# A change to a kernel

A Trainium2 kernel in raw Bass. Each change is traced through the code before it is run; then its result is given, and at the end why.

## The inputs

From the reference program:

~~~python
D_MODEL = 1024
BATCH = 1
SEQ = 1024
DEPTH = 1
HEAD_DIM = 64
N_HEADS_A = 8
WIDTH_A = N_HEADS_A * HEAD_DIM
DILATED_PATTERNS = ((128, 1), (512, 4), (2048, 16))
N_HEADS_B = 4
DIFF_DIM = HEAD_DIM
DIFF_V_DIM = 2 * DIFF_DIM
WIDTH_B = N_HEADS_B * DIFF_V_DIM
MIX_WIDTH = WIDTH_A + WIDTH_B
IN_PROJ_COLS = 3 * WIDTH_A + 3 * WIDTH_B
ROPE_THETA = 500000.0
ROT_DIM = HEAD_DIM // 4
BLOCK = 128
NORM_EPS = 1e-6
ATTN_SCALE = 1.0 / math.sqrt(HEAD_DIM)
PEER_HEADS = 8
N_KEYS = 128
N_EXPERTS = N_KEYS * N_KEYS
KEY_DIM = 128
PEER_TOPK = 16
TOKEN_CHUNK = 128
kernel_name = "hybrid_dilated_diffattn_peer"
_drawn_inputs = setup_inputs
def setup_inputs(seed: int = 0) -> dict:
    key = jax.random.key(seed)
    ks = jax.random.split(key, 19)
    f32 = jnp.float32
    L = DEPTH
    def nrm(k, shape, scale):
        return jax.random.normal(k, shape, f32) * scale
    def gain(k, shape):
        return 1.0 + 0.02 * jax.random.normal(k, shape, f32)
    return {
        "x": jax.random.normal(ks[0], (BATCH, SEQ, D_MODEL), f32),
        "attn_norm_g": gain(ks[1], (L, D_MODEL)),
        "w_in": nrm(ks[2], (L, D_MODEL, IN_PROJ_COLS), D_MODEL ** -0.5),
        "q_norm_a": gain(ks[3], (L, HEAD_DIM)),
        "k_norm_a": gain(ks[4], (L, HEAD_DIM)),
        "out_norm_a": gain(ks[5], (L, WIDTH_A)),
        "q_norm_b": gain(ks[6], (L, DIFF_DIM)),
        "k_norm_b": gain(ks[7], (L, DIFF_DIM)),
        "lambda_q1": nrm(ks[8], (L, DIFF_DIM), 0.1),
        "lambda_k1": nrm(ks[9], (L, DIFF_DIM), 0.1),
        "lambda_q2": nrm(ks[10], (L, DIFF_DIM), 0.1),
        "lambda_k2": nrm(ks[11], (L, DIFF_DIM), 0.1),
        "out_norm_b": gain(ks[12], (L, WIDTH_B)),
        "w_out": nrm(ks[13], (L, MIX_WIDTH, D_MODEL), MIX_WIDTH ** -0.5),
        "ffn_norm_g": gain(ks[14], (L, D_MODEL)),
        "w_peer_q": nrm(ks[15], (L, D_MODEL, PEER_HEADS * 2 * KEY_DIM), D_MODEL ** -0.5),
        "peer_sub_keys": nrm(ks[16], (L, PEER_HEADS, 2, N_KEYS, KEY_DIM), KEY_DIM ** -0.5),
        "peer_u": nrm(ks[17], (L, N_EXPERTS, D_MODEL), D_MODEL ** -0.5),
        "peer_v": nrm(ks[18], (L, N_EXPERTS, D_MODEL), (PEER_HEADS * PEER_TOPK) ** -0.5),
    }
def setup_inputs(seed=0):
    import zlib
    import numpy as np
    out = dict(_drawn_inputs(seed))
    spreads = {}
    factors = {'q_norm_a': 4.501,
     'k_norm_a': 5.583,
     'out_norm_a': 16.509,
     'q_norm_b': 5.618,
     'k_norm_b': 6.036,
     'lambda_k1': 8.0,
     'lambda_q2': 8.0,
     'out_norm_b': 21.368,
     'ffn_norm_g': 30.651}
    for name, (base, spread) in spreads.items():
        noise = np.random.default_rng([zlib.crc32(name.encode()), seed]).standard_normal(out[name].shape)
        drawn = base * np.exp(spread * noise) if base else spread * noise
        out[name] = __import__('jax').numpy.asarray(drawn.astype(out[name].dtype))
    for name, factor in factors.items():
        out[name] = (out[name] * factor).astype(out[name].dtype)
    return out
~~~

## The kernel

This version passes the check below. Parts that the changes do not touch are left out, as marked.

~~~python
import math
from contextlib import ExitStack
import numpy as np
import concourse.bass as bass
from concourse import mybir
F32 = mybir.dt.float32
U32 = mybir.dt.uint32
BF16 = mybir.dt.bfloat16
ALU = mybir.AluOpType
ACT = mybir.ActivationFunctionType
AX_X = mybir.AxisListType.X
P = 128
SEQ, D = 1024, 1024
TILES = SEQ // P
KC = D // P
HD = 64
HEADS_A, HEADS_B = 8, 4
MAPS = HEADS_A + 2 * HEADS_B
PATTERNS = ((128, 1), (512, 4), (2048, 16))
COLS = 512
ROT = HD // 4
HALF = ROT // 2
SCALE = 1.0 / math.sqrt(HD)
EPS = 1e-6
LAM_INIT = 0.8 - 0.6 * math.exp(0.0)
PH, NK, TOPK = 8, 128, 16
PICKS = PH * TOPK
NEG = -1e30
MASK_W = 2 * SEQ - P
SLOTS = 64
LAG = 24
ROWS_STEP = 38
OFFSET = 5
ROWS_AT = ROWS_STEP + OFFSET
STRETCHED = 4
LAST_STAGE = TILES
NARROW = 3
IN_PSUM = 2
GROUPS = PICKS // TOPK
RU, RV = 5, 6
RW = 4
RD = 6
PAIR = 2
TOKS = P // PAIR
CUT = 256
PIECES = D // CUT
PRE_SLOTS = 18
EARLY = 3
Q_CHUNKS, K_CHUNKS, V_CHUNKS = (0, 1, 6, 7), (2, 3, 8, 9), (4, 5, 10, 11)
EARLY_ORDER = Q_CHUNKS + K_CHUNKS + V_CHUNKS
LATE_ORDER = V_CHUNKS[0:2] + Q_CHUNKS + V_CHUNKS[2:4] + K_CHUNKS
LOAD_CHUNKS = EARLY_ORDER + EARLY_ORDER + LATE_ORDER
TILE_GROUPS = ((0,), (1, 2), (3, 4, 5, 6, 7))
SLOTS_0 = tuple(OFFSET + s for s in (17, 18, 24, 25, 31, 32, 33, 35, 36, 38, 39, 41, 42, 44, 45, 47, 48, 50, 51, 53, 54, 55, 56, 57))
SLOTS_12 = tuple(range(OFFSET, OFFSET + 60, 2))
X_PLACES = ((-1, 0), (-1, 12), (-1, 13), (0, 63), (1, 0), (1, 1), (1, 2), (1, 3))
RX, RY = 5, 3
def lin(e, s):
    return e * SLOTS + s if e >= 0 else s - PRE_SLOTS
def slot_of(t, k):
    return k + (min(k // 2, OFFSET) if t >= STRETCHED else OFFSET)
class Unit:
    def __init__(self, n, tile, chunk, load, place):
        self.n, self.tile, self.chunk, self.load, self.place = n, tile, chunk, load, place
        self.is_v = chunk in V_CHUNKS
        self.is_q = chunk in Q_CHUNKS
        self.part = (V_CHUNKS if self.is_v else Q_CHUNKS if self.is_q else K_CHUNKS).index(chunk)
        self.gain = 2 * (self.part // 2) + (0 if self.is_q else 1)
        e, s = place
        self.slot = lin(e, s)
        if e < 0:
            self.bank = (("acc", 0), ("acc", 1), ("O", 0))[n % 3]
        elif e == 0 and s < OFFSET + 30:
            self.bank = "acc", n % 2
        elif e == 0:
            self.bank = "O", 0
        elif s < OFFSET + 20:
            self.bank = ("S", "T")[(s - OFFSET) // 2 % 2], 1
        else:
            self.bank = "O", 0
def list_units():
    places = [(-1, s) for s in range(3, 15)] + [(0, s) for s in SLOTS_0] + [(e, s) for e in (1, 2) for s in SLOTS_12]
    units = []
    for load, chunk in enumerate(LOAD_CHUNKS):
        for tile in TILE_GROUPS[load // len(EARLY_ORDER)]:
            units.append(Unit(len(units), tile, chunk, load, places[len(units)]))
    turned = stored = 0
    for u in units:
        u.before = max((o.n for o in units[:u.n] if o.bank == u.bank), default=None)
        u.turn = u.store = None
        if not u.is_v:
            u.turn, turned = turned, turned + 1
        if u.is_q and u.tile:
            u.store, stored = stored, stored + 1
        u.first = all(o.load != u.load for o in units[:u.n])
        u.last = all(o.load != u.load for o in units[u.n + 1:])
    return units
UNITS = list_units()
UNIT_AT = {u.slot: u for u in UNITS}
LOADS = len(LOAD_CHUNKS)
MID_LOAD = len(EARLY_ORDER)
LATE_LOAD = min(u.load for u in UNITS if u.tile >= EARLY)
LATE_UNIT = min(u.n for u in UNITS if u.tile >= EARLY)
LAST_OF_LOAD = {u.load: u for u in UNITS if u.last}
TURNS = sum(not u.is_v for u in UNITS)
def rows_at(e, s):
    return divmod(max(lin(e, s) + SLOTS - ROWS_AT, 0), SLOTS)
MOVE_PICK = PICKS * IN_PSUM + 2 * (SLOTS + OFFSET + 1 - ROWS_AT)
def step_at(t, s):
    for k in range(SLOTS - OFFSET):
        if slot_of(t, k) == s:
            return k
    return None
def x_at(e, s, back):
    found = [t for t, place in enumerate(X_PLACES) if lin(*place) == lin(e, s) - back]
    return found[0] if found else None
def unit_at(e, s, back):
    return UNIT_AT.get(lin(e, s) - back)
def turns_of(tile):
    return 1 + max(u.turn for u in UNITS if u.tile == tile and not u.is_v)
def stores_of(tile):
    return 1 + max(u.store for u in UNITS if u.tile == tile and u.is_q)
def products_of(tile):
    return 1 + max(u.n for u in UNITS if u.tile == tile)
W_OUT_CHUNKS = KC
def w_chunks(t):
    return 2 * PH + (W_OUT_CHUNKS if t < EARLY else 0)
def w_first(t):
    return sum(w_chunks(i) for i in range(t))
def w_place(t, i):
    if t < EARLY:
        if i < W_OUT_CHUNKS:
            return lin(t, slot_of(t, 21 + i // 2))
        i -= W_OUT_CHUNKS
    return lin(t, slot_of(t, 27 + 6 * (i // 4) + i % 4))
W_LIST = [(t, i) for t in range(TILES) for i in range(w_chunks(t))]
class Signal:
    def __init__(self, sem, per_tile, unit=1):
        self.sem, self.per_tile, self.unit = sem, per_tile, unit
    def at(self, tile, k):
        return tile * (self.per_tile * self.unit) + k * self.unit
class Chain:
    def __init__(self, eng, sem):
        self.eng, self.sem, self.k = eng, sem, 0
    def __call__(self, ins):
        self.k += 1
        ins.then_inc(self.sem, 1)
        self.eng.wait_ge(self.sem, self.k)
def hybrid_layer(nc, x, attn_norm_g, w_in, q_norm_a, k_norm_a, out_norm_a, q_norm_b, k_norm_b,
# ... lines 150 to 153 left out
    with ctx:
        def sb(name, shape, dt=F32):
            return ctx.enter_context(nc.sbuf_tensor(name, shape, dt))
        def sem(name):
            return ctx.enter_context(nc.semaphore(name))
        def signal(name, per_tile, unit=1):
            return Signal(sem(name), per_tile, unit)
        q_dram = nc.dram_tensor("q_scratch", [TILES, P, KC * P], F32, kind="Internal").ap()
        ident = sb("ident", [P, P])
        KT = sb("KT", [P, KC, SEQ])
        V = sb("V", [P, TILES, D])
# ... lines 165 to 168 left out
        BIG = 34624
        big = sb("big", [P, BIG])
        at = [0]
        def carve(cols):
            at[0] += cols
            assert at[0] <= BIG
            return big[:, at[0] - cols:at[0]]
# ... lines 176 to 183 left out
        S = carve(2 * SEQ).rearrange("p (b n) -> p b n", b=2)
        turned = carve(KC * P).rearrange("p (k n) -> p k n", k=KC)
        QT_flat = carve(KC * P)
        QT = QT_flat.rearrange("p (k n) -> p k n", k=KC)
# ... lines 188 to 231 left out
        LATE_MASK = SEQ - EARLY * P
# ... lines 233 to 237 left out
        def xnT(t):
            return xnT_late[:, t - EARLY] if t >= EARLY else KT[:, :, (5 + t) * P:(6 + t) * P]
        cut = S[:, 0, 0:2 * NK]
# ... lines 241 to 244 left out
        psum = ctx.enter_context(nc.psum_tensor("psum", [P, 8, COLS], F32))
# ... lines 246 to 249 left out
        def keys_bank(half):
            return psum[:, 2 - 2 * half:4 - 2 * half, :].rearrange("p b (k n) -> p (b k) n", n=P)
        def unit_bank(u):
            return pO_a if u.bank[0] == "O" else {"S": pS, "acc": pAcc, "T": pT}[u.bank[0]][:, u.bank[1], :]
        def score_bank(t, c):
            return pS[:, 0, 0:min(reach(t) - c * COLS, COLS)] if t >= NARROW else pS_row[:, 0:reach(t)]
        def out_bank(t, n):
            return pO_a if t >= NARROW and n else pS[:, n, :]
        def key_bank(t, h):
            return pO_a if t >= NARROW and h % 2 else pS[:, h % 2, :]
# ... lines 260 to 339 left out
        def stages():
            for e in range(-1, LAST_STAGE + 1):
                yield e, e if 0 <= e < TILES else None
        def slots(e):
            return range(PRE_SLOTS if e < 0 else SLOTS if e < LAST_STAGE else ROWS_AT + LAG // 2 + 1)
        def u_tile(re):
            return re - 1 if 1 <= re <= TILES else None
        def v_pick(e, p):
            g = (e - 1) * PICKS + p - LAG
            return g if 0 <= g < SEQ else None
        def u_pick(p):
            return p // TOPK * TOPK + p % PAIR * (TOPK // PAIR) + p % TOPK // PAIR
        def half_rows(c):
            return slice(c * TOKS, (c + 1) * TOKS)
        def rows(ap, t):
            return ap[bass.ds(t * P, P), :]
        def col(vec, k):
            return vec.rearrange("(k p) -> p k", k=k)
        def reach(t):
            return (t + 1) * P
        def parts(t):
            return -(-reach(t) // COLS) if t >= NARROW else 1
        def part(t, m, c):
            return sum(MAPS * parts(i) for i in range(t)) + m * parts(t) + c
        def buffers_b(b):
            return b % 2, 1 - b % 2
        def wait_out(eng, t):
            if t < EARLY:
                eng.wait_ge(w_used, w_first(t) + W_OUT_CHUNKS)
            else:
                eng.wait_ge(out_ready, t - EARLY + 1)
        row = lambda z: z.rearrange("(a n) -> a n", a=1)
        @block.sync
        def _(sp):
            stored = [0, 0]
            def load_x(t):
                if t == EARLY:
                    sp.wait_ge(keys_turned, 2)
                if t == 5:
                    sp.wait_ge(lam_step, 4)
                sp.dma_start(V[:, t, :], rows(x, t)).then_inc(x_in[t], 16)
            def load_w_in(l):
                chunk = LOAD_CHUNKS[l]
                if l >= RX:
                    sp.wait_ge(proj_ready, LAST_OF_LOAD[l - RX].n + 1)
                sp.dma_start(w_in_ring[:, l % RX], w_in[:, chunk * CUT:(chunk + 1) * CUT].rearrange("(k p) n -> p k n", p=P))\
                  .then_inc(w_in_in[l % RX], 16)
            def load_w_mid(l):
                chunk, r = LOAD_CHUNKS[l], (l - MID_LOAD) % RY
                if l >= MID_LOAD + RY:
                    sp.wait_ge(proj_ready, LAST_OF_LOAD[l - RY].n + 1)
                sp.dma_start(w_in_mid[:, r], w_in[:, chunk * CUT:(chunk + 1) * CUT].rearrange("(k p) n -> p k n", p=P))\
                  .then_inc(w_mid_in[r], 16)
            def load_w_late(l, kq):
                chunk = LOAD_CHUNKS[l]
                if l == LATE_LOAD:
                    sp.wait_ge(proj_ready, LATE_UNIT)
                elif kq < 3:
                    sp.wait_ge(late_used, 3 * (l - 1 - LATE_LOAD) + kq + 1)
                else:
                    sp.wait_ge(proj_ready, LAST_OF_LOAD[l - 1].n + 1)
                sp.dma_start(w_in_late[:, 2 * kq:2 * kq + 2],
                             w_in[2 * kq * P:2 * (kq + 1) * P, chunk * CUT:(chunk + 1) * CUT]
                             .rearrange("(k p) n -> p k n", p=P)).then_inc(w_late_in[kq], 16)
            def load_w(m):
                t, i = W_LIST[m]
                if m >= RW:
                    sp.wait_ge(w_used, m - RW + 1)
                if t < EARLY and i < W_OUT_CHUNKS:
                    sp.dma_start(w_flat[:, m % RW], w_out[i * P:(i + 1) * P, :]).then_inc(w_loaded[m % RW], 16)
                else:
                    j, kp = divmod(i - (W_OUT_CHUNKS if t < EARLY else 0), 4)
                    sp.dma_start(w_ring[:, m % RW], w_peer_q[2 * kp * P:2 * (kp + 1) * P, j * COLS:(j + 1) * COLS]
                                 .rearrange("(k p) n -> p k n", p=P)).then_inc(w_loaded[m % RW], 16)
            def store_q(u):
                sp.wait_ge(turn_kept, u.turn + 1)
                sp.dma_start(q_dram[u.tile, :, 2 * u.part * P:2 * (u.part + 1) * P],
                             q_stage[:, u.store % 2].rearrange("p k n -> p (k n)")).then_inc(q_stored[u.store % 2], 16)
                stored[u.store % 2] += 1
            def load_qt(t):
                for r in range(2):
                    sp.wait_ge(q_stored[r], 16 * stored[r])
                sp.wait_ge(s_ready, part(t, 0, 0))
                if t > NARROW:
                    sp.wait_ge(o_normed.sem, o_normed.at(t - 1, 1))
                sp.wait_ge(h_added.sem, h_added.at(t - 1, 1))
                sp.dma_start(QT, q_dram[t]).then_inc(qt_loaded.sem, 16)
            def load_x2(t):
                if t >= 2:
                    sp.wait_ge(y_stored.sem, y_stored.at(t - 2, 1))
                sp.dma_start(hn[:, t % 2, :], rows(x, t)).then_inc(x2_loaded.sem, 16)
            def load_late_rest():
                sp.wait_ge(proj_kept, len(UNITS))
                sp.wait_ge(turn_kept, TURNS)
                sp.dma_start(mask_a[:, 0:LATE_MASK], c_mask_a[:, 0:LATE_MASK]).then_inc(masks_late, 16)
                sp.dma_start(mask_b[:, 0:LATE_MASK], c_mask_b[:, 0:LATE_MASK]).then_inc(masks_late, 16)
                for r in range(2):
                    sp.wait_ge(q_stored[r], 16 * stored[r])
                sp.dma_start(w_out_sb, w_out.rearrange("(k p) n -> p k n", p=P)).then_inc(w_out_in, 16)
            load_x(0)
            sp.dma_start(key_raw, peer_sub_keys.rearrange("h c k d -> k (h c) d")).then_inc(keys_in, 16)
            for l in range(RX):
                load_w_in(l)
            load_x(1)
            load_x(2)
            sp.dma_start(mask_a[:, LATE_MASK:SEQ], c_mask_a[:, LATE_MASK:SEQ]).then_inc(consts_b, 16)
            sp.dma_start(mask_b[:, LATE_MASK:SEQ], c_mask_b[:, LATE_MASK:SEQ]).then_inc(consts_b, 16)
            sp.dma_start(gain_f[:, :], col(ffn_norm_g, KC), allow_slow_non_contiguous=True).then_inc(consts_b, 16)
            sp.dma_start(iota, c_iota).then_inc(consts_b, 16)
            sp.dma_start(gain_o[:, 0:KC // 2], col(out_norm_a, KC // 2), allow_slow_non_contiguous=True).then_inc(consts_b, 16)
            sp.dma_start(gain_o[:, KC // 2:KC], col(out_norm_b, KC // 2), allow_slow_non_contiguous=True).then_inc(consts_b, 16)
            for e, tf in stages():
                for s in slots(e):
                    re, r = rows_at(e, s)
                    ty = re - 2
                    if e < 0 and s == 8:
                        for l in range(MID_LOAD, MID_LOAD + RY):
                            load_w_mid(l)
                    if e == 0 and s == 0:
                        for m in range(RW):
                            load_w(m)
                        load_x2(0)
                    if e == 0 and s == 45:
                        for t in range(EARLY, TILES):
                            load_x(t)
                    if e == 1 and s == 1:
                        for kq in range(4):
                            load_w_late(LATE_LOAD, kq)
                    u = unit_at(e, s, 3)
                    if u and u.store is not None:
                        store_q(u)
                    u = unit_at(e, s, 0)
                    if u and u.last and u.load + RX < MID_LOAD:
                        load_w_in(u.load + RX)
                    if u and u.last and MID_LOAD <= u.load and u.load + RY < LATE_LOAD:
                        load_w_mid(u.load + RY)
                    if u and u.last and u.load >= LATE_LOAD and u.load + 1 < LOADS:
                        for kq in range(4):
                            load_w_late(u.load + 1, kq)
                    for m in range(RW, len(W_LIST)):
                        if w_place(*W_LIST[m - RW]) == lin(e, s):
                            load_w(m)
                    if e == EARLY and s == 3:
                        load_late_rest()
                    if ty >= 0 and r == LAG // 2:
                        sp.wait_ge(y_ready.sem, y_ready.at(ty, 1))
                        sp.dma_start(rows(out, ty), hn[:, ty % 2, :]).then_inc(y_stored.sem, 16)
                    if e >= 1 and tf is not None and s == LAG // 2 + 2:
                        load_x2(tf)
                    if tf is not None and tf + 1 < TILES and s == ROWS_AT + LAG // 2 + 2:
                        load_qt(tf + 1)
            sp.wait_ge(y_stored.sem, y_stored.at(TILES - 1, 1))
        @block.gpsimd
        def _(pool):
            def gather_u(g):
                t, p = divmod(g, PICKS)
                if g == 0:
                    pool.wait_ge(proj_ready, LAST_OF_LOAD[MID_LOAD - 1].n + 1)
                if p % TOPK == 0:
                    pool.wait_ge(idx_ready.sem, idx_ready.at(t, p // TOPK + 1))
                if g >= RU:
                    pool.wait_ge(u_used.sem, g - RU + 1)
                nc.gpsimd.indirect_dma_start(
                    out=u_ring[:, g % RU, :], out_offset=None, in_=peer_u,
                    in_offset=bass.IndirectOffsetOnAxis(ap=idx[:, t % 2, u_pick(p):u_pick(p) + 1], axis=0))\
                    .then_inc(u_loaded[g % RU], 16)
            def gather_v(g):
                t, p = divmod(g, PICKS)
                q, c = divmod(p, PAIR)
                if g >= RV:
                    pool.wait_ge(v_used.sem, g - RV + 1)
                nc.gpsimd.indirect_dma_start(
                    out=v_ring[:, g % RV, :], out_offset=None, in_=peer_v,
                    in_offset=bass.IndirectOffsetOnAxis(ap=idx_v[:, t % 2, c, q:q + 1], axis=0))\
                    .then_inc(v_loaded[g % RV], 16)
            for g in range(SEQ + LAG):
                if g < SEQ:
                    gather_u(g)
                if g >= LAG:
                    gather_v(g - LAG)
        @block.tensor
        def _(pe):
            def turn_x(t):
                if t == 0:
                    pe.wait_ge(ident_in, 16)
                pe.wait_ge(xn_ready, t + 1)
                if t:
                    pe.wait_ge(xnT_ready, t)
                if t == EARLY:
                    pe.wait_ge(qp_kept.sem, qp_kept.at(0, PH // 2))
                for k in range(KC):
                    last = nc.tensor.transpose(pT8[:, k, :], V[:, t, k * P:(k + 1) * P], ident[:, :])
                last.then_inc(xn_turned, 1)
            def turn_keys(half):
                if half == 0:
                    pe.wait_ge(ident_in, 16)
                    pe.wait_ge(keys_in, 16)
                for g in range(PH):
                    last = nc.tensor.transpose(keys_bank(half)[:, g, :], key_raw[:, half * PH + g, :], ident[:, :])
                last.then_inc(keys_turned, 1)
            def project(u):
# ... lines 541 to 543 left out
                if u.first and mid:
                    pe.wait_ge(w_mid_in[(u.load - MID_LOAD) % RY], 16 * ((u.load - MID_LOAD) // RY + 1))
                elif u.first and not late:
                    pe.wait_ge(w_in_in[u.load % RX], 16 * (u.load // RX + 1))
                if u.bank == ("O", 0) and u.place[0] < 0:
                    pe.wait_ge(keys_kept, 2)
                if u.before is not None:
                    pe.wait_ge(proj_kept, u.before + 1)
                if u.bank[0] == "S":
# ... lines 553 to 578 left out
            def bank_free(e, k, *banks):
                s = slot_of(e, k)
                done = [u.n for u in UNITS if u.bank in banks and u.slot < lin(e, s)]
                if done:
                    pe.wait_ge(proj_kept, max(done) + 1)
                turns = [u.turn for u in UNITS if not u.is_v and u.slot + 3 < lin(e, s)]
                if ("O", 1) in banks and turns:
                    pe.wait_ge(turn_kept, max(turns) + 1)
# ... lines 587 to 633 left out
            def turn_o(t):
                pe.wait_ge(o_normed.sem, o_normed.at(t, 1))
                bank_free(t, 19, ("T", 1))
                for k in range(KC):
                    last = nc.tensor.transpose(pT8[:, k, :], S[:, 0, k * P:(k + 1) * P], ident[:, :])
                last.then_inc(o_turned.sem, 1)
# ... lines 640 to 656 left out
            def spread_gain(t):
                if t == 0:
                    pe.wait_ge(consts_b, 16 * 6)
                pe.wait_ge(oT_ready.sem, oT_ready.at(t, 1))
                for k in range(KC):
                    last = nc.tensor.transpose(pT8[:, k, :], gain_f[:, k:k + 1].to_broadcast((P, P)), ident[:, :])
                last.then_inc(gain_spread.sem, 1)
            def turn_hn(t):
                pe.wait_ge(hn_ready.sem, hn_ready.at(t, 1))
                for k in range(KC):
                    last = nc.tensor.transpose(pT8[:, k, :], hn[:, t % 2, k * P:(k + 1) * P], ident[:, :])
                last.then_inc(hn_turned.sem, 1)
# ... lines 669 to 715 left out
            def front(t, s, third):
# ... lines 717 to 732 left out
                if third == 2:
# ... lines 734 to 743 left out
                    if s == 26:
                        turn_hn(t)
            for e, tf in stages():
                for s in slots(e):
                    re, r = rows_at(e, s)
                    k = None if tf is None else step_at(tf, s)
                    if e < 0 and s == 0:
                        turn_keys(0)
                    for third in range(3):
                        if k is not None:
                            front(tf, k, third)
                        if third == 1:
                            g = v_pick(re, PAIR * r)
                            if g is not None:
                                add_rows(g)
                            u = unit_at(e, s, 0)
                            if u:
                                project(u)
                            u = unit_at(e, s, 3)
                            if u and not u.is_v:
                                turn_unit(u)
                    t = x_at(e, s, 1 if e >= 0 else 0)
                    if t is not None:
                        turn_x(t)
                    if e < 0 and s == 0:
                        turn_keys(1)
        @block.scalar
        def _(act_e):
# ... lines 772 to 776 left out
            def load_consts():
                e.dma_start(cos, c_cos.rearrange("(t p) n -> p t n", p=P)).then_inc(consts_in, 16)
                e.dma_start(sin, c_sin.rearrange("(t p) n -> p t n", p=P)).then_inc(consts_in, 16)
                for n, g in enumerate((q_norm_a, k_norm_a, q_norm_b, k_norm_b)):
                    e.dma_start(gain_qk[:, n, :], row(g).to_broadcast((P, HD))).then_inc(consts_in, 16)
            def load_lam():
                for n, z in enumerate((lambda_q1, lambda_q2, lambda_k1, lambda_k2)):
                    e.dma_start(lam_in[:, n, :], row(z).to_broadcast((P, HD))).then_inc(lam_loaded, 16)
            def norm_x(t):
                e.wait_ge(x_in[t], 16)
                e.activation(xnT(t), V[:, t, :].rearrange("p (k n) -> p k n", k=KC), ACT.Square, scale=1.0 / math.sqrt(D),
                             accum_out=mean_x[:, t:t + 1]).then_inc(x_squared, 1)
                e.wait_ge(x_squared, t + 1)
                e.activation(rms_x[:, t:t + 1], mean_x[:, t:t + 1], ACT.Sqrt, bias=eps).then_inc(x_root, 1)
                e.wait_ge(x_rms, t + 1)
                e.activation(V[:, t, :], V[:, t, :], ACT.Copy, scale=rms_x[:, t:t + 1]).then_inc(xn_ready, 1)
            def keep_keys(half):
                e.wait_ge(keys_turned, half + 1)
                e.activation(keysT[:, half * PH:(half + 1) * PH, :], keys_bank(half), ACT.Copy).then_inc(keys_kept, 1)
            def exp_lam():
                e.wait_ge(lam_step, 2)
                e.activation(lam_s, lam_s, ACT.Exp).then_inc(lam_exp, 1)
            def square_unit(u):
                e.wait_ge(proj_ready, u.n + 1)
                for h in range(4):
                    last = e.activation(squares[:, h * HD:(h + 1) * HD], unit_bank(u)[:, h * HD:(h + 1) * HD], ACT.Square,
                                        scale=SCALE, accum_out=mean_u[:, u.turn % 2, h:h + 1])
                last.then_inc(squared, 1)
                e.wait_ge(squared, u.turn + 1)
                e.activation(rms_u[:, u.turn % 2], mean_u[:, u.turn % 2], ACT.Sqrt, bias=eps).then_inc(unit_root, 1)
            def keep_unit(u):
                bank = unit_bank(u)
                if u.is_v:
                    e.wait_ge(proj_ready, u.n + 1)
                    last = e.activation(V[:, u.tile, u.part * CUT:(u.part + 1) * CUT], bank[:, 0:CUT], ACT.Copy)
                else:
                    e.wait_ge(unit_rms, u.turn + 1)
                    if u.turn >= 2:
                        e.wait_ge(unit_turned, u.turn - 1)
                    for h in range(4):
                        last = e.activation(raw[:, u.turn % 2, h * HD:(h + 1) * HD], bank[:, h * HD:(h + 1) * HD],
                                            ACT.Copy, scale=rms_u[:, u.turn % 2, h:h + 1])
                last.then_inc(proj_kept, 1)
            def keep_turn(u):
                e.wait_ge(unit_turned, u.turn + 1)
                blocks = slice(2 * u.part, 2 * u.part + 2)
                if u.store is not None:
                    if u.store >= 2:
                        e.wait_ge(q_stored[u.store % 2], 16 * (u.store // 2))
# ... lines 826 to 832 left out
            def make_sel(g):
                t, p = divmod(g, PICKS)
                q, c = divmod(p, PAIR)
                if g == 0:
                    e.wait_ge(folded_ready, 1)
                if p % TOPK == 0:
                    e.wait_ge(act_ready.sem, g // TOPK + 1)
                if g >= RD:
                    e.wait_ge(v_used.sem, g - RD + 1)
                e.activation(sel[:, g % RD, :], folded, ACT.Copy, scale=act[:, t % 2, c, q:q + 1])\
                 .then_inc(sel_ready.sem, 1)
            def gelu(j):
                t, k = divmod(j, GROUPS)
                group = dot[:, t % 2, k * TOPK:(k + 1) * TOPK]
                e.wait_ge(u_used.sem, (j + 1) * TOPK)
                e.activation(group, group, ACT.Gelu).then_inc(gelu_done.sem, 1)
            def exp_scores(t, m):
                e.wait_ge(s_masked, part(t, m + 1, 0))
                if m == 0 and t:
                    e.wait_ge(o_read.sem, o_read.at(t - 1, 1))
                buf = m % 2 if m < HEADS_A else buffers_b((m - HEADS_A) // 2)[m % 2]
                row_ = S[:, buf, 0:reach(t)]
                e.activation(row_, row_, ACT.Exp, bias=neg_max[:, m:m + 1], scale=-1.0,
                             accum_out=den[:, m:m + 1]).then_inc(p_ready.sem, 1)
            def keep_pT(t, a):
                e.wait_ge(p_turned.sem, p_turned.at(t, a + 1))
                if a:
                    e.wait_ge(o_ready.sem, o_ready.at(t, a))
                elif t:
                    e.wait_ge(w_used, w_first(t))
                e.activation(turned[:, 0:t + 1, :], pT8[:, 0:t + 1, :], ACT.Copy).then_inc(pT_ready.sem, 1)
            def move_hn(t):
                e.wait_ge(hn_ready.sem, hn_ready.at(t, 1))
                if t > IN_PSUM:
                    e.wait_ge(u_used.sem, u_used.at(t, 0))
                else:
                    e.wait_ge(selected.sem, selected.at(t, PH))
                    e.wait_ge(turn_kept, TURNS)
                e.activation(hn_ps, hn[:, t % 2, :], ACT.Copy).then_inc(hn_moved, 1)
            def front_early(t, s):
                if s == 0 and t == IN_PSUM + 1:
                    move_hn(IN_PSUM)
                if s == ROWS_STEP and t > IN_PSUM:
                    move_hn(t)
                if s < MAPS and parts(t) == 1:
                    exp_scores(t, s)
                if s == 18:
                    e.wait_ge(o_mean.sem, o_mean.at(t, 1))
                    e.activation(rms, ssq, ACT.Sqrt).then_inc(o_root.sem, 1)
                if s == 25:
                    e.wait_ge(h_ready.sem, h_ready.at(t, 1))
                    e.activation(S[:, 1, :], h, ACT.Square, scale=1.0 / math.sqrt(D), accum_out=ssq_h)\
                     .then_inc(h_summed.sem, 1)
                    e.wait_ge(h_summed.sem, h_summed.at(t, 1))
                    e.activation(rms_h, ssq_h, ACT.Sqrt, bias=eps).then_inc(h_root.sem, 1)
                if s in (44, 57):
                    half = (s - 44) // 13
                    e.wait_ge(gate_shifted.sem, gate_shifted.at(t, half + 1))
                    g = gate[:, t % 2, half * TOKS:(half + 1) * TOKS]
                    e.activation(g, g, ACT.Exp).then_inc(gate_exp.sem, 1)
            def front_late(t, s):
                if 1 <= s < 1 + HEADS_A:
                    keep_pT(t, s - 1)
                if s in (10, 12, 14, 16):
                    keep_pT(t, HEADS_A + (s - 10) // 2)
                if s < MAPS and parts(t) > 1:
                    exp_scores(t, s)
                if s == 26:
                    e.wait_ge(hn_turned.sem, hn_turned.at(t, 1))
                    wait_out(e, t)
                    e.activation(turned, pT8, ACT.Copy).then_inc(hnT_ready.sem, 1)
                if 30 <= s < 30 + 3 * PH and (s - 30) % 6 == 0:
                    j = (s - 30) // 6
                    e.wait_ge(w_used, w_first(t) + (W_OUT_CHUNKS if t < EARLY else 0) + 4 * (j + 1))
                    if j:
                        e.wait_ge(sc_ready.sem, sc_ready.at(t, 2 * j))
                    elif t:
                        e.wait_ge(sc_ready.sem, sc_ready.at(t - 1, PH))
                    e.activation(qp, pT[:, j % 2, :].rearrange("p (i n) -> p i n", i=4), ACT.Copy).then_inc(qp_kept.sem, 1)
            for stage, tf in stages():
                for s in slots(stage):
                    re, r = rows_at(stage, s)
                    for p in (2 * r + 2, 2 * r + 3):
                        g = v_pick(re, p)
                        if g is not None:
                            make_sel(g)
                    u = unit_at(stage, s, 1)
                    if u:
                        keep_unit(u)
                    k = None if tf is None else step_at(tf, s)
                    if k is not None:
                        front_early(tf, k)
                    j = (re - 1) * GROUPS + r // 8 - 1
                    if r % 8 == 0 and 0 <= j < TILES * GROUPS:
                        gelu(j)
                    if k is not None:
                        front_late(tf, k)
                    u = unit_at(stage, s, 0)
                    if u and not u.is_v:
                        square_unit(u)
                    u = unit_at(stage, s, 3)
                    if u and not u.is_v:
                        keep_turn(u)
                    t = x_at(stage, s, 0)
                    if t is not None:
                        norm_x(t)
                    if stage < 0 and s == 0:
                        load_consts()
                        keep_keys(0)
                        keep_keys(1)
                    if stage < 0 and s == 2:
                        load_lam()
                    if stage < 0 and s == 10:
                        exp_lam()
        @block.vector
        def _(dve):
            v = nc.vector
            def norm_x(t):
                dve.wait_ge(x_root, t + 1)
                v.reciprocal(rms_x[:, t:t + 1], rms_x[:, t:t + 1]).then_inc(x_rms, 1)
            def keep_xT(t):
                dve.wait_ge(xn_turned, t + 1)
                v.tensor_tensor(xnT(t), pT8, gain_x.unsqueeze(2).to_broadcast((P, KC, P)), ALU.mult).then_inc(xnT_ready, 1)
            def make_lam():
                dve.wait_ge(lam_loaded, 16 * 4)
                v.tensor_tensor(lam_pr, lam_in[:, 0:2, :], lam_in[:, 2:4, :], ALU.mult).then_inc(lam_step, 1)
                dve.wait_ge(lam_step, 1)
                v.tensor_reduce(lam_s, lam_pr, AX_X, ALU.add).then_inc(lam_step, 1)
            def end_lam():
                dve.wait_ge(lam_exp, 1)
                v.tensor_tensor(neg_lam[:, :], lam_s[:, 1:2], lam_s[:, 0:1], ALU.subtract).then_inc(lam_step, 1)
                dve.wait_ge(lam_step, 3)
                v.tensor_scalar(neg_lam[:, :], neg_lam[:, :], -LAM_INIT, None, ALU.add).then_inc(lam_step, 1)
                dve.wait_ge(lam_step, 4)
            def norm_unit(u):
                dve.wait_ge(unit_root, u.turn + 1)
                v.reciprocal(rms_u[:, u.turn % 2], rms_u[:, u.turn % 2]).then_inc(unit_rms, 1)
            def rotate_unit(u):
                dve.wait_ge(proj_kept, u.n + 1)
                g = raw[:, u.turn % 2].rearrange("p (g n) -> p g n", n=HD)
                st(v.tensor_tensor(g, g, gain_qk[:, u.gain:u.gain + 1, :].to_broadcast((P, 4, HD)), ALU.mult))
                x1, x2 = g[:, :, 0:HALF], g[:, :, HALF:ROT]
                ct = cos[:, u.tile:u.tile + 1, :].to_broadcast((P, 4, HALF))
                si = sin[:, u.tile:u.tile + 1, :].to_broadcast((P, 4, HALF))
                v.tensor_tensor(rope[:, 0], x1, ct, ALU.mult)
                v.tensor_tensor(rope[:, 1], x2, si, ALU.mult)
                v.tensor_tensor(rope[:, 2], x2, ct, ALU.mult)
                st(v.tensor_tensor(rope[:, 3], x1, si, ALU.mult))
                v.tensor_tensor(x1, rope[:, 0], rope[:, 1], ALU.subtract)
                v.tensor_tensor(x2, rope[:, 2], rope[:, 3], ALU.add).then_inc(rotated, 1)
            st = Chain(dve, front_step)
            heads = lambda z: z.rearrange("p (h n) -> p h n", h=PH)
            wide = lambda z, n: z.unsqueeze(2).to_broadcast((P, z.shape[1], n))
            O, O2 = S[:, 0, :], S[:, 1, :]
            Q_a = QT[:, 0:KC // 2, :].rearrange("p k n -> p (k n)").rearrange("p (h n) -> p h n", n=HD)
            O_a, O2_a = (z[:, 0:COLS].rearrange("p (h n) -> p h n", n=HD) for z in (O, O2))
            O_b, O2_b = (z[:, COLS:D].rearrange("p (h n) -> p h n", n=P) for z in (O, O2))
            def attention(t, m, c):
                dve.wait_ge(s_ready, part(t, m, c) + 1)
                if m == 0 and t == 0:
                    dve.wait_ge(consts_b, 16 * 6)
                if m == 0 and t == EARLY:
                    dve.wait_ge(masks_late, 16 * 2)
                if c:
                    dve.wait_ge(s_masked, part(t, m, c))
                elif 2 <= m <= HEADS_A + 1:
                    dve.wait_ge(p_turned.sem, p_turned.at(t, m - 1))
                elif m > HEADS_A + 1 and m % 2:
                    dve.wait_ge(p_turned.sem, p_turned.at(t, HEADS_A + (m - HEADS_A - 1) // 2))
                elif m > HEADS_A + 1:
                    dve.wait_ge(mixed.sem, mixed.at(t, (m - HEADS_A) // 2))
                buf = m % 2 if m < HEADS_A else buffers_b((m - HEADS_A) // 2)[m % 2]
                mask = mask_a if m < HEADS_A else mask_b
                src, n0 = score_bank(t, c), c * COLS
# ... lines 1007 to 1011 left out
            def mix(t, b):
                m, w = HEADS_A + 2 * b, reach(t)
                one, two = buffers_b(b)
                dve.wait_ge(p_ready.sem, p_ready.at(t, m + 2))
                st(v.reciprocal(ratio[:, b:b + 1], den[:, m + 1:m + 2]))
                st(v.scalar_tensor_tensor(ratio[:, b:b + 1], den[:, m:m + 1], neg_lam[:, :], ratio[:, b:b + 1],
                                          ALU.mult, ALU.mult))
                v.scalar_tensor_tensor(S[:, one, 0:w], S[:, two, 0:w], ratio[:, b:b + 1], S[:, one, 0:w],
                                       ALU.mult, ALU.add).then_inc(mixed.sem, 1)
            def read_o_a(t):
                dve.wait_ge(o_ready.sem, o_ready.at(t, HEADS_A))
                st(v.reciprocal(inv_den[:, 0:HEADS_A], den[:, 0:HEADS_A]))
                v.tensor_tensor(Q_a, pO_a.rearrange("p (h n) -> p h n", n=HD), wide(inv_den[:, 0:HEADS_A], HD),
                                ALU.mult).then_inc(o_a_read, 1)
# ... lines 1026 to 1048 left out
            def norm_o(t):
                dve.wait_ge(o_root.sem, o_root.at(t, 1))
                st(v.reciprocal(rms, rms))
                st(v.tensor_scalar(rms[:, HEADS_A:], rms[:, HEADS_A:], 1.0 - LAM_INIT, None, ALU.mult))
                v.tensor_tensor(O_a, Q_a if t >= NARROW else O_a, wide(rms[:, 0:HEADS_A], HD), ALU.mult)
                v.tensor_tensor(O_b, O_b, wide(rms[:, HEADS_A:], P), ALU.mult).then_inc(o_normed.sem, 1)
            def keep_oT(t):
                dve.wait_ge(o_turned.sem, o_turned.at(t, 1))
                v.tensor_tensor(turned, pT8, gain_o[:, :].unsqueeze(2).to_broadcast((P, KC, P)), ALU.mult)\
                 .then_inc(oT_ready.sem, 1)
            def residual(t):
                wait_out(dve, t)
                dve.wait_ge(x2_loaded.sem, x2_loaded.at(t, 1))
                if t < NARROW:
                    v.tensor_tensor(h, pS_row, hn[:, t % 2, :], ALU.add).then_inc(h_ready.sem, 1)
                else:
                    v.tensor_tensor(h[:, 0:COLS], pS[:, 0, :], hn[:, t % 2, 0:COLS], ALU.add)
                    v.tensor_tensor(h[:, COLS:D], pO_a, hn[:, t % 2, COLS:D], ALU.add).then_inc(h_ready.sem, 1)
            def norm_h(t):
                dve.wait_ge(h_root.sem, h_root.at(t, 1))
                st(v.reciprocal(rms_h, rms_h))
                dve.wait_ge(gain_spread.sem, gain_spread.at(t, 1))
                v.scalar_tensor_tensor(hn[:, t % 2, :], h, rms_h, pT.rearrange("p b n -> p (b n)"),
                                       ALU.mult, ALU.mult).then_inc(hn_ready.sem, 1)
            def best16(values, spare, best, where):
                st(v.max(best[:, 0:8], values))
                v.max_index(where[:, 0:8], best[:, 0:8], values)
                st(v.match_replace(spare, best[:, 0:8], values, 3.0 * NEG))
                st(v.max(best[:, 8:16], spare))
                return v.max_index(where[:, 8:16], best[:, 8:16], spare)
            def select_part(t, h, c):
                if c == 0:
                    dve.wait_ge(sc_ready.sem, sc_ready.at(t, h + 1))
                last = best16(key_bank(t, h)[:, c * P:(c + 1) * P], cut[:, c * P:(c + 1) * P],
                              top_c[:, h, c, :], idx_c[:, h, c, :])
                if c == 1:
                    last.then_inc(selected.sem, 1)
                    dve.wait_ge(selected.sem, selected.at(t, h + 1))
            def select_pairs(t, h):
                st(v.tensor_tensor(cand.rearrange("p (i j) -> p i j", i=TOPK),
                                   top_c[:, h, 0, :].unsqueeze(2).to_broadcast((P, TOPK, TOPK)),
                                   top_c[:, h, 1:2, :].to_broadcast((P, TOPK, TOPK)), ALU.add))
                st(v.max(top_s[:, h, 0:8], cand))
            def select_rest(t, h):
                where, best = pos[:, h * TOPK:(h + 1) * TOPK], top_s[:, h, :]
                v.max_index(where[:, 0:8], best[:, 0:8], cand)
                st(v.match_replace(cand2, best[:, 0:8], cand, 3.0 * NEG))
                st(v.max(best[:, 8:16], cand2))
                st(v.max_index(where[:, 8:16], best[:, 8:16], cand2))
# ... lines 1098 to 1112 left out
            def four_heads(z, half):
                return z[:, half * TOKS:(half + 1) * TOKS].rearrange("p (h n) -> p h n", n=TOPK)
            def shift_gate(t, half):
                best = top_s[:, half * 4:(half + 1) * 4, :]
                v.tensor_tensor(four_heads(gate[:, t % 2, :], half), best, best[:, :, 0:1].to_broadcast((P, 4, TOPK)),
                                ALU.subtract).then_inc(gate_shifted.sem, 1)
            def norm_gate(t, half):
                g, total = four_heads(gate[:, t % 2, :], half), gsum[:, half * 4:(half + 1) * 4]
                dve.wait_ge(gate_exp.sem, gate_exp.at(t, half + 1))
                st(v.tensor_reduce(total, g, AX_X, ALU.add))
                st(v.reciprocal(total, total))
                st(v.tensor_tensor(g, g, total.unsqueeze(2).to_broadcast((P, 4, TOPK)), ALU.mult))
            def front_a(t, s):
                if s in (10, 12, 14, 16):
                    mix(t, (s - 10) // 2)
                if s == 10 and t >= NARROW:
                    read_o_a(t)
                if s < MAPS:
                    attention(t, s, 0)
                if s == 18:
                    read_o(t)
                if s == 19:
                    norm_o(t)
                if s == 25:
                    residual(t)
                if s == 26:
                    norm_h(t)
                if 32 <= s < 32 + 3 * PH:
                    h, k = divmod(s - 32, 3)
                    if k == 0:
                        select_part(t, h, 0)
                    if k == 1:
                        select_part(t, h, 1)
                    if k == 2:
                        select_rest(t, h)
                if s in (44, 57):
                    shift_gate(t, (s - 44) // 13)
                if s in (45, 58):
                    norm_gate(t, (s - 45) // 13)
            def front_b(t, s):
                if s < MAPS and parts(t) > 1:
                    attention(t, s, 1)
                if s == 18:
                    square_o(t)
                if s == 20:
                    keep_oT(t)
                if 32 <= s < 32 + 3 * PH:
                    h, k = divmod(s - 32, 3)
                    if k == 1:
                        select_pairs(t, h)
                    if k == 2:
                        expert_index(t, h)
            def dot_row(t, p):
                g = t * PICKS + p
                dve.wait_ge(u_loaded[g % RU], 16 * (g // RU + 1))
                if g == MOVE_PICK or p == 0 and t > IN_PSUM:
                    dve.wait_ge(hn_moved, t - IN_PSUM + 1)
                elif p == 0:
                    dve.wait_ge(hn_ready.sem, hn_ready.at(t, 1))
                row_ = u_ring[:, g % RU, :]
                v.tensor_tensor_reduce(out=row_, in0=row_, in1=hn_ps if g >= MOVE_PICK else hn[:, t % 2, :], scale=1.0, scalar=0.0, op0=ALU.mult,
                                       op1=ALU.add, accum_out=dot[:, t % 2, p:p + 1]).then_inc(u_used.sem, 1)
            def weigh(k0):
                t, k = divmod(k0, GROUPS)
                cols = slice(k * TOPK, (k + 1) * TOPK)
                half = TOPK // PAIR
                q = slice(k * half, (k + 1) * half)
                dve.wait_ge(gelu_done.sem, k0 + 1)
                for c in range(PAIR):
                    mine = dot[half_rows(c), t % 2, cols].rearrange("p (q j) -> p q j", j=PAIR)
                    for j in range(PAIR):
                        last = v.tensor_tensor(act[half_rows(j), t % 2, c, q], mine[:, :, j],
                                               gate[half_rows(c), t % 2, k * TOPK + j * half:k * TOPK + (j + 1) * half], ALU.mult)
                last.then_inc(act_ready.sem, 1)
            def finish(t):
                row_ = hn[:, t % 2, :]
                dve.wait_ge(v_used.sem, v_used.at(t, PICKS))
                v.tensor_copy(row_, pAcc.rearrange("p b n -> p (b n)")).then_inc(y_ready.sem, 1)
            v.memset(eps, EPS).then_inc(eps_set, 1)
            dve.wait_ge(ident_in, 16)
            v.tensor_tensor(folded, ident[:, 0:TOKS], ident[:, TOKS:P], ALU.add).then_inc(folded_ready, 1)
            for e, tf in stages():
                for s in slots(e):
                    re, r = rows_at(e, s)
                    tu = u_tile(re)
                    u = unit_at(e, s, 1)
                    if u and not u.is_v:
                        norm_unit(u)
                    if tu is not None and r:
                        dot_row(tu, 2 * r)
                    j = (re - 1) * GROUPS + (r - 1) // 8 - 1
                    if r % 8 == 1 and 0 <= j < TILES * GROUPS:
                        weigh(j)
                    k = None if tf is None else step_at(tf, s)
                    if k is not None:
                        front_a(tf, k)
                    if r == LAG // 2 and re >= 2:
                        finish(re - 2)
                    if tu is not None and not r:
                        dot_row(tu, 0)
                    if tu is not None:
                        dot_row(tu, 2 * r + 1)
                    if k is not None:
                        front_b(tf, k)
                    u = unit_at(e, s, 2)
                    if u and not u.is_v:
                        if u.turn == 0:
                            dve.wait_ge(consts_in, 16 * 6)
                        rotate_unit(u)
                    t = x_at(e, s, 0)
                    if t is not None:
                        norm_x(t)
                    t = x_at(e, s, 1 if e >= 0 else 0)
                    if t is not None:
                        if t == 0:
                            dve.wait_ge(gain_in, 16)
                        keep_xT(t)
                    if e < 0 and s == 9:
                        make_lam()
                    if e < 0 and s == 12:
                        end_lam()
def tables():
    pos = np.arange(SEQ, dtype=np.float32)
    inv_freq = np.float32(500000.0) ** (-np.arange(0, ROT, 2, dtype=np.float32) / np.float32(ROT))
    ang = (pos[:, None] * inv_freq[None, :]).astype(np.float32)
    dist = SEQ - P + np.arange(P)[:, None] - np.arange(MASK_W)[None, :]
    count = sum(((dist >= 0) & (dist % d == 0) & (dist <= w)).astype(np.int64) for w, d in PATTERNS)
    mask_a = np.where(count > 0, np.log(np.maximum(count, 1)) / SCALE, NEG).astype(np.float32)
    mask_b = np.where(dist >= 0, 0.0, NEG).astype(mybir.dt.np(BF16))
    return {"c_ident": np.eye(P, dtype=np.float32), "c_cos": np.cos(ang), "c_sin": np.sin(ang),
            "c_mask_a": mask_a, "c_mask_b": mask_b,
            "c_iota": np.broadcast_to(np.arange(TOPK, dtype=np.float32), (P, TOPK)).copy()}
NAMES = ("x", "attn_norm_g", "w_in", "q_norm_a", "k_norm_a", "out_norm_a", "q_norm_b", "k_norm_b",
         "lambda_q1", "lambda_k1", "lambda_q2", "lambda_k2", "out_norm_b", "w_out", "ffn_norm_g",
         "w_peer_q", "peer_sub_keys", "peer_u", "peer_v")
def kernel(**inputs):
    import concourse.bacc as bacc
    from concourse.bass_utils import run_bass_kernel_spmd
    nc = bacc.Bacc("TRN2", target_bir_lowering=False, num_devices=1)
    arrays, args = {}, []
    named = [(n, np.ascontiguousarray(np.asarray(inputs[n])[0])) for n in NAMES] + list(tables().items())
    for name, a in named:
        arrays[f"in_{name}"] = a
        args.append(nc.dram_tensor(f"in_{name}", a.shape, mybir.dt.from_np(a.dtype), kind="ExternalInput").ap())
    args.append(nc.dram_tensor("out_h", (SEQ, D), F32, kind="ExternalOutput").ap())
    hybrid_layer(nc, *args)
    r = run_bass_kernel_spmd(nc, [arrays], core_ids=[0])
    return r.results[0]["out_h"].reshape(1, SEQ, D)
~~~

## The check

Each version is built for the chip and then run in the instruction-level simulator with its race detector on. The run must end, and the outputs must be finite and agree with the reference within bounds. A version can fail by a data race, a semaphore race, a deadlock, NaN or inf, wrong values, a read of memory that it has not written, or a refusal by the build. The simulator fills memory that was never written with NaN and refuses most reads of bytes that still belong to an earlier tile.

## Change 1, to the kernel above

~~~diff
--- before.py
+++ after.py
@@ -51,9 +51,9 @@
 LATE_ORDER = V_CHUNKS[0:2] + Q_CHUNKS + V_CHUNKS[2:4] + K_CHUNKS
 LOAD_CHUNKS = EARLY_ORDER + EARLY_ORDER + LATE_ORDER
 TILE_GROUPS = ((0,), (1, 2), (3, 4, 5, 6, 7))
-SLOTS_0 = tuple(OFFSET + s for s in (17, 18, 24, 25, 31, 32, 33, 35, 36, 38, 39, 41, 42, 44, 45, 47, 48, 50, 51, 53, 54, 55, 56, 57))
+SLOTS_0 = tuple(OFFSET + s for s in (17, 18, 26, 28, 34, 35, 36, 38, 39, 40, 41, 42, 44, 45, 47, 48, 50, 51, 53, 54, 55, 56, 57, 58))
 SLOTS_12 = tuple(range(OFFSET, OFFSET + 60, 2))
-X_PLACES = ((-1, 0), (-1, 12), (-1, 13), (0, 63), (1, 0), (1, 1), (1, 2), (1, 3))
+X_PLACES = ((-1, 0), (-1, 7), (-1, 10), (0, 63), (1, 0), (1, 1), (1, 2), (1, 3))
 RX, RY = 5, 3
 def lin(e, s):
     return e * SLOTS + s if e >= 0 else s - PRE_SLOTS
@@ -452,7 +452,7 @@
                 for s in slots(e):
                     re, r = rows_at(e, s)
                     ty = re - 2
-                    if e < 0 and s == 8:
+                    if e < 0 and s == 12:
                         for l in range(MID_LOAD, MID_LOAD + RY):
                             load_w_mid(l)
                     if e == 0 and s == 0:
@@ -916,12 +916,12 @@
                         g = v_pick(re, p)
                         if g is not None:
                             make_sel(g)
+                    k = None if tf is None else step_at(tf, s)
+                    if k is not None:
+                        front_early(tf, k)
                     u = unit_at(stage, s, 1)
                     if u:
                         keep_unit(u)
-                    k = None if tf is None else step_at(tf, s)
-                    if k is not None:
-                        front_early(tf, k)
                     j = (re - 1) * GROUPS + r // 8 - 1
                     if r % 8 == 0 and 0 <= j < TILES * GROUPS:
                         gelu(j)
@@ -1195,9 +1195,6 @@
                 for s in slots(e):
                     re, r = rows_at(e, s)
                     tu = u_tile(re)
-                    u = unit_at(e, s, 1)
-                    if u and not u.is_v:
-                        norm_unit(u)
                     if tu is not None and r:
                         dot_row(tu, 2 * r)
                     j = (re - 1) * GROUPS + (r - 1) // 8 - 1
@@ -1206,6 +1203,9 @@
                     k = None if tf is None else step_at(tf, s)
                     if k is not None:
                         front_a(tf, k)
+                    u = unit_at(e, s, 1)
+                    if u and not u.is_v:
+                        norm_unit(u)
                     if r == LAG // 2 and re >= 2:
                         finish(re - 2)
                     if tu is not None and not r:
~~~

### Trace

1. Hunks in order.
   - `SLOTS_0`: new places for units 14–35 (stage 0), changing slots and possibly banks acc/O0.
   - `X_PLACES`: tiles 1 and 2 move from slots 12, 13 to 7, 10 of stage -1 (V, xnT in KT, pT8).
   - SP: `load_w_mid(12..14)` moves from s 8 to s 12 (`w_in_mid`, `w_mid_in`).
   - ACT: `front_early` now precedes `keep_unit` (`proj_kept`, raw, V).
   - DVE: `norm_unit` moves after `dot_row`, `weigh` and `front_a` (`unit_rms`, `rms_u`).

2. Counts. The new tuple holds 24 entries, as twelve chunks times tiles 1, 2 require. Slots are 22, 23, 31, 33, 39, 40, 41, 43–47, 49, 50, 52, 53, then V units at 55, 56, 58–63. Below 35 there are still four, so acc holds n = 12..15 and O0 the rest. All are distinct and below 64, so `UNIT_AT` loses none.

3. Does tile 1 at slot 7 starve? SP issues `load_x(1)` and `load_x(2)` before any staged wait. At s = 7 ACT runs keep 3, square 4, keep_turn 1, then `norm_x(1)`. DVE runs norm 3, rotate 2, `norm_x(1)`, `keep_xT(1)`; PE projects 4, turns unit 1, then `turn_x(1)`. Every wait points to an earlier slot or earlier on the peer. If a keys bank is shared with pT8, unit 2 at slot 5 has already made PE wait `keys_kept` 2. xnT(1) is KT columns 768–895, away from tile 0's keys. At s = 10 `norm_x(2)` precedes `exp_lam`, whose `lam_step` 2 comes from DVE s = 9. No cycle.

4. The mid loads now follow `load_w_in(10)` and `(11)`, hence a stronger `proj_ready` 7 rather than 5. The first consumer is at stage 0 slot 22. Closed.

5. Does `front_early` wait on something that needs the delayed `keep_unit`?
   - Slot 23 (k = 18): ACT waits `o_mean`; DVE does `read_o`, then `norm_unit(12)` (root from slot 22), then `square_o`. Unit 12 is in acc 0, which unit 13 (acc 1) does not need.
   - k = 25 in stages 1, 2 (slot 30): `h_ready` needs the out projection; its W_out chunks sit at k = 21–24, and the last S1 unit, slot 21, is kept at 22.
   - Slot 24: `turn_o` needs T1's unit of slot 23, but ACT has no k = 19 branch and `norm_o` needs only `o_root`.
   - k = 44, 57: `gate_shifted` comes from `front_a`, before `norm_unit`. The one at k = 57 depends on no unit.

6. Does the later `norm_unit` close a loop through `project`? Consecutive O0 units do: at slot 40 PE's `project(17)` waits for unit 16 kept; ACT waits `unit_rms`; DVE first runs `select_part(0, 1, 0)`, which waits `sc_ready` 2. Slot 46 (k = 41) likewise waits `sc_ready` 4. A deadlock follows only if those key scores are issued after third 1 of that same slot. `front` and `key_scores` are left out. Printed queries for heads 2j, 2j+1 end at k = 30+6j with `qp_kept`, so the scores may go in from 31+6j; at k = 35 head 1 has four steps of room. Other paired slots (k = 36, 39, 40, 42, 45, 48) meet no `sc_ready` wait; k = 45's `gate_exp` comes from k = 44. Nothing printed makes a cycle.

7. In stages 1, 2 units are on odd slots and keeps on even ones, so `project` never waits in a keep's slot. `attention` for reach 256 or 384 reads S0, and the units beside it use S1, T1. `weigh` takes `gelu_done` from the preceding slot. Closed.

8. Unit 35 now sits at slot 63. ACT's `norm_x(3)` there precedes `keep_unit(35)`, which moved to (1,0). Could its scratch `xnT(3)` overwrite weights being read? The carve is left out. ACT has waited `proj_ready` 35 through unit 34's keep, so mid ring slots 0 and 1 are finished; only ring slot 2 (load 23) remains live. Tile 4's `norm_x` follows `keep_unit(35)`, which waits 36. `load_w_late` waits `proj_ready` 36 as well. No overlap is shown.

9. SP order: load 23 is issued at slot 56, before `load_qt(1)` at 57. Tile 1 and 2 Q stores end at slot 46. `keep_turn` for store 6 at slot 44 needs store 4, issued at 42. `rms_u` and raw alternate by turn, with `keep_unit` and `square_unit` in ACT program order and `unit_rms` between. Closed.

10. No printed fault was found. The riskiest points are the `sc_ready` wait ahead of `norm_unit`, closed as far as printed by `qp_kept` at k = 30+6j, and `norm_x(3)`, whose scratch placement is unseen. The forecast is a pass, with deadlock as the main remaining risk.

Verdict before the run: it passes the check (chance of passing: 77 in 100).

### Result

The version deadlocked.

~~~text
DeadlockException: Deadlock detected!
simulate(): machine quiescent with 22 timeline(s) still parked — deadlock:
  core 0 I-157: parked on SemWait { wait: SyncWait { sync_type: semaphore, id: 168, ant_name: Some("turn_kept"), wait_mode: sem_ge_imm, wait_value: Some(16), wait_reg: None }, receive_overhead_ns: 0 }
  core 0 I-17756: parked on SemWait { wait: SyncWait { sync_type: semaphore, id: 167, ant_name: Some("unit_turned"), wait_mode: sem_ge_imm, wait_value: Some(16), wait_reg: None }, receive_overhead_ns: 8 }
  core 0 I-21991: parked on SemWait { wait: SyncWait { sync_type: semaphore, id: 157, ant_name: Some("unit_root"), wait_mode: sem_ge_imm, wait_value: Some(19), wait_reg: None }, receive_overhead_ns: 7 }
[cut]
~~~

## Trying a fix

The message, cut before PE's wait, leaves ACT at `unit_turned` 16, DVE at `unit_root` 19 and SP at `turn_kept` 16. DVE's value is `norm_unit(22)`, so ACT has not reached `square_unit(22)`: it stands in `keep_unit(21)` at slot 46, which needs turn 15, unit 19. SP's is `store_q(19)`. Changed `SLOTS_0` puts units 19–22 at 43, 44, 45, 46, the last two sharing bank O0. At slot 46 PE calls `project(22)`, waiting `proj_kept` 22 for unit 21, before `turn_unit(19)`: a cycle. Four consecutive Q/K slots must be broken up. Replacing offset 40 with 31 does so, leaves units 22 onward alone, and avoids shifting later pairs onto even heads' `sc_ready` slots. Stage -1 rotates three banks, stages 1 and 2 space units apart, and V keeps need no turn.

~~~diff
--- before.py
+++ after.py
@@ -52,5 +52,5 @@
 LOAD_CHUNKS = EARLY_ORDER + EARLY_ORDER + LATE_ORDER
 TILE_GROUPS = ((0,), (1, 2), (3, 4, 5, 6, 7))
-SLOTS_0 = tuple(OFFSET + s for s in (17, 18, 26, 28, 34, 35, 36, 38, 39, 40, 41, 42, 44, 45, 47, 48, 50, 51, 53, 54, 55, 56, 57, 58))
+SLOTS_0 = tuple(OFFSET + s for s in (17, 18, 26, 28, 31, 34, 35, 36, 38, 39, 41, 42, 44, 45, 47, 48, 50, 51, 53, 54, 55, 56, 57, 58))
 SLOTS_12 = tuple(range(OFFSET, OFFSET + 60, 2))
 X_PLACES = ((-1, 0), (-1, 7), (-1, 10), (0, 63), (1, 0), (1, 1), (1, 2), (1, 3))
~~~

The tuple keeps 24 distinct places and at most three consecutive Q/K ones, so PE reaches each needed `turn_unit` before the blocking `project`. Unit 16 returns to its original slot 36; units 17–21 stay later than in the passing version, and acc still holds units 12–15. The main risk is a hidden fault after slot 46, among the late V units, `norm_x(3)` scratch or the moved `norm_unit`, which the stopped run never reached. Chance of passing: 82 in 100.

The patched version passed the check.

The pass confirms that breaking up the run removes the wait cycle. The body of `turn_unit`, which must raise `unit_turned`, is left out, and the message does not show PE's wait; PE's place in the cycle is read from the printed order of the calls and the printed waits. It tests the hunks together, so none is proven alone, and the patched version was not run on a chip. The patch cures the fault and gives up only unit 16's new place and part of the delay of units 17 to 21. Keeping later pairs off even heads' `sc_ready` slots rests on a guess at the left-out key scoring.

## Why change 1 failed

The rule is the code's own: in-order queues with crossed semaphore waits. In one bank, unit n+1 may be projected one slot after a Q/K unit n only if the turn that frees n's `raw` buffer, that of unit n-2, is issued earlier. Before the change, Q/K units in bank `("O", 0)` ran at most three slots in a row. A chip (not run) would hang too, since no wait in the cycle can be met.

The trace in hindsight. Step 6 failed. It named the "paired slots" where `project` waits for the previous slot's unit, but followed `keep_unit` only into `unit_rms` and DVE's `sc_ready`. Its "Nothing printed makes a cycle" skipped `e.wait_ge(unit_turned, u.turn - 1)`. Step 9 said `rms_u` and raw "alternate by turn" and closed on ACT order and `unit_rms`, without asking what frees a `raw` buffer: the turn two units earlier.

Step 2 had already listed "43–47". Writing out slot 46 for PE and ACT would have shown it: the printed loop calls `project(u)` before `turn_unit(u)`, and project's printed wait is `u.before + 1`.

Step 10 repeated the error in "No printed fault was found". The `sc_ready` wait, which it named first among its riskiest points, was not the fault; its general mention of deadlock does not identify this cycle.

To carry over. When units of a software pipeline are moved closer together, write out one crowded slot per engine in issue order and follow every wait of the stage that frees the bank, including its wait for a ring buffer freed by a later stage of an older unit.
